# A change to a kernel

A Trainium2 kernel in raw Bass. Each change is traced through the code before it is run; then its result is given, and at the end why.

## The inputs

From the reference program:

~~~python
D_MODEL = 1024
BATCH = 1
SEQ = 128
DEPTH = 1
DEC_BATCH = 1
DEC_SEQ = 512
PAST_LEN = 256
GRID_W = 64
RET_HEADS = 4
RET_KD = D_MODEL // 8
RET_VD = D_MODEL // 4
RET_CHUNK = 128
DIFF_HEADS = 8
DIFF_HD = D_MODEL // 16
Q_BLOCK = 128
ROPE_BASE = 10000.0
N_GROUPS = 4
EXPERTS_PER_GROUP = 8
N_EXPERTS = N_GROUPS * EXPERTS_PER_GROUP
EXPERT_TOP_K = 2
EXPERT_FF = D_MODEL // 4
NORM_EPS = 1e-6
RET_QK_W = RET_HEADS * RET_KD
RET_V_W = RET_HEADS * RET_VD
DIFF_QK_W = DIFF_HEADS * 2 * DIFF_HD
DIFF_V_W = DIFF_HEADS * 2 * DIFF_HD
IN_WIDTHS = (RET_QK_W, RET_QK_W, RET_V_W, RET_V_W, DIFF_QK_W, DIFF_QK_W, DIFF_V_W, D_MODEL, D_MODEL)
IN_SPLITS = tuple(sum(IN_WIDTHS[:i + 1]) for i in range(len(IN_WIDTHS) - 1))
IN_W = sum(IN_WIDTHS)
kernel_name = 'hybrid_retention_diffattn_hmoe_diffusion_step'
F32 = jnp.float32
~~~

The reference program's inputs, by name, type and shape:

~~~text
x_prompt: float32 [1, 128, 1024]
x_sample: float32 [1, 512, 1024]
cache_diff_k: float32 [1, 1, 256, 8, 2, 64]
cache_diff_v: float32 [1, 1, 256, 8, 128]
state_ret_fwd: float32 [1, 1, 4, 128, 256]
state_ret_bwd: float32 [1, 1, 4, 128, 256]
c: float32 [1, 1024]
c_ctx: float32 [1024]
w_ada: float32 [1, 1024, 6144]
b_ada: float32 [1, 6144]
norm1_g: float32 [1, 1024]
norm2_g: float32 [1, 1024]
w_in: float32 [1, 1024, 8192]
ret_decay_fwd: float32 [1, 4]
ret_decay_bwd: float32 [1, 4]
ret_norm_g: float32 [1, 1024]
diff_lambda_q1: float32 [1, 64]
diff_lambda_k1: float32 [1, 64]
diff_lambda_q2: float32 [1, 64]
diff_lambda_k2: float32 [1, 64]
diff_subln_g: float32 [1, 128]
w_ret_o: float32 [1, 1024, 1024]
w_diff_o: float32 [1, 1024, 1024]
w_o: float32 [1, 1024, 1024]
router_group_w: float32 [1, 1024, 4]
router_group_b: float32 [1, 4]
router_expert_w: float32 [1, 1024, 32]
router_expert_b: float32 [1, 32]
moe_w_gate: float32 [1, 32, 1024, 256]
moe_w_up: float32 [1, 32, 1024, 256]
moe_w_down: float32 [1, 32, 256, 1024]
final_norm_g: float32 [1024]
~~~

## The kernel

This version passes the check below. Parts that the changes do not touch are left out, as marked.

~~~python
from contextlib import ExitStack
import numpy as np
import concourse.bass as bass
from concourse import mybir
F32 = mybir.dt.float32
F32R = mybir.dt.float32r
I32 = mybir.dt.int32
U32 = mybir.dt.uint32
ALU = mybir.AluOpType
ACT = mybir.ActivationFunctionType
AXX = mybir.AxisListType.X
P = 128
D = 1024
KC = D // P
NT = 5
PT = NT - 1
N512 = 512
N256 = 256
RH, RK, RV = 4, 128, 256
AH, DH = 8, 64
CTX = 256
KEYS = 512 + CTX
GRP, EPG, NE, FF = 4, 8, 32, 256
BLK = 64
PAIRS = NE // 2
OVER = 20
SLOTS = (NE + OVER) * BLK
NPAIR = (NE + OVER) // 2
EPS = 1e-6
BIG = 1e30
# ... lines 31 to 51 left out
    at, off = 0, {}
# ... lines 53 to 66 left out
    at, roff = 0, {}
# ... lines 68 to 71 left out
def build(nc, a, o, coff, roff, nconst, nroute):
    ctx = ExitStack()
    with ctx:
        sem_names = {}
        def sem(name):
            s = ctx.enter_context(nc.semaphore(name))
            sem_names[name] = s
            return s
        def sb(name, shape, dt=F32):
            return ctx.enter_context(nc.sbuf_tensor(name, shape, dt))
        KB = 256
        arena_base = -(-nc.sbuf_base // 32) * 32
        arena = sb("arena", [P, 198 * KB])
        def at(kb, n, kb_end=None):
            v = arena[:, int(kb * KB):int(kb * KB) + n]
            return v
        def split_at(name, kb, k, n, dt=F32R):
            return nc.alloc_sbuf_tensor_at(name, [P, k, n], dt, offset=arena_base + int(kb * 1024))
        def tiles(kb, t, n):
            return at(kb, t * n).rearrange("p (t n) -> p t n", t=t)
        setup_n = coff["ident"][0]
        const, const0 = sb("const", [P, nconst - setup_n]), at(20, setup_n)
        def C(k):
            lo, hi = coff[k]
            return const0[:, lo:hi] if lo < setup_n else const[:, lo - setup_n:hi - setup_n]
        dq, dk, dv = tiles(0, NT, N512), tiles(10, NT, N512), tiles(20, NT, N512)
# ... lines 98 to 105 left out
        for kind, whole_kb, high_kb in (("h", 158, 118), ("o", 138, 118), ("od", 118, 178), ("m", 178, 138)):
            left[kind] = (split_at(kind + "_whole", whole_kb, NT, D, F32), split_at(kind + "_high", high_kb, NT, D),
                          split_at(kind + "_low", whole_kb, NT, D))
        rv, gd_t = tiles(138, NT, D), tiles(138, NT, D)
        xn = tiles(0, NT, D)
        merge = tiles(158, NT, D)
        od = tiles(178, NT, D)
        states_b = tiles(178, 4, D)
        ret = tiles(178, NT, D)
        state_f, state_out = at(50, D), tiles(54, 2, D)
        rqT, rkT = at(62, N512), at(64, N512)
        qf, qb = at(66, N512), at(68, N512)
        sm, ks = at(70, N512), tiles(72, 2, N512)
        square_t = at(76, D)
        qz = [tiles(50 + 4 * i, 2, N512) for i in range(2)]
        kT = [at(58 + 3.5 * i, KEYS + P) for i in range(2)]
        qzp = [at(65 + i, 2 * P).rearrange("p (c n) -> p c n", c=2) for i in range(2)]
        probs = at(67, 2 * KEYS).rearrange("p (c n) -> p c n", c=2)
        mixed = at(73, KEYS)
        mixedT = [at(76 + 3 * i, KEYS) for i in range(2)]
        ada_place = [at(kb, 4 * N512) for kb in (178, 186, 138, 146, 118, 126, 158, 166)]
        ada_slot = lambda i: i if i < KC else i % 2
        ada_turn = lambda i: 1 if i < KC else (i - KC) // 2 + 2
        bias_rows, mod_rows = tiles(50, 3, N512), tiles(56, 3, N512)
        rows = at(62, P)
        rows_t = at(62.5, P)
        ccol = at(63, KC * 32).rearrange("p (k m) -> p k m", k=KC)
        lam_in = at(64, 4 * DH).rearrange("p (v n) -> p v n", v=4)
        decay_e = at(65, 8 * P).rearrange("p (h n) -> p h n", h=8)
# ... lines 135 to 143 left out
        R = lambda k: route[:, roff[k][0]:roff[k][1]]
# ... lines 145 to 156 left out
        def scratch(n):
            v = at(scr_at[0], n)
            scr_at[0] += -(-n // 8) / 32
            return v
# ... lines 161 to 199 left out
        kd, cd = sb("kd", [P, 8]), sb("cd", [P, 8])
        lam_s, neg_lam = sb("lam_s", [P, 2]), sb("neg_lam", [P, 1])
        ret_mask = sb("ret_mask", [P, RH, P])
        q_dec = sb("q_dec", [P, 8, P])
        bn_s, bn_a = sb("bn_s", [P, RH, 6]), sb("bn_a", [P, RH, 2])
        var_e, ret_rstd = sb("var_e", [P, RH]), sb("ret_rstd", [P, RH])
        mx, neg_mx = sb("mx", [P, 2]), sb("neg_mx", [P, 2, 2])
        den, rden, coef = sb("den", [P, 2, 2]), sb("rden", [P, 2, 2]), sb("coef", [P, 2])
        od_ss, od_rstd = sb("od_ss", [P, NT, AH]), sb("od_rstd", [P, NT, AH])
        ps = ctx.enter_context(nc.psum_tensor("ps", [P, 8, N512], F32))
        B = lambda i: ps[:, i, :]
        psf = ps[:].rearrange("p b n -> p (b n)")
        score = [psf[:, 2 * N512:2 * N512 + KEYS], psf[:, 2 * N512 + KEYS:2 * N512 + 2 * KEYS]]
        h2_dram = nc.dram_tensor("h2_rows", [NT * P, D], F32).ap()
        gates_dram = nc.dram_tensor("gates", [2, P, NT, D], F32).ap()
        y_dram = nc.dram_tensor("y_rows", [SLOTS, D], F32).ap()
        mod_dram = nc.dram_tensor("mod_rows_dram", [2, 6 * D], F32).ap()
        w_in = a["w_in"][0]
        off = dict(rq=0, rk=512, rv0=1024, rv1=1536, rg0=2048, rg1=2560, dq0=3072, dq1=3584, dk0=4096,
                   dk1=4608, dv0=5120, dv1=5632, gr0=6144, gr1=6656, gd0=7168, gd1=7680)
        SECTIONS = ["rq", "rk", "rv0", "rv1", "dq0", "dk0", "dv0", "rg0", "rg1", "gr0", "gr1", "gd0", "gd1", "dq1", "dk1", "dv1",
                    "wr0", "wr1", "wd0", "wd1", "wo0", "wo1"]
        UNITS = [(s, hh) for s in SECTIONS for hh in range(2)]
        unit_at = {u: i for i, u in enumerate(UNITS)}
        LEFT = lambda s: {"wr": "o", "wd": "od", "wo": "m"}.get(s[:2], "h")
        def section_source(s, hh):
            if s in off:
                m, c = w_in, off[s]
            else:
                m = {"wr": a["w_ret_o"], "wd": a["w_diff_o"], "wo": a["w_o"]}[s[:2]][0]
                c = 512 * int(s[2])
            return m[:, c + N256 * hh:c + N256 * (hh + 1)].rearrange("(k p) n -> p k n", p=P)
        plan = []
        dense = []
        def put_dense(*item):
            plan.append(("dense", len(dense)))
            dense.append(item)
        def emit(item):
            if item[0] in ("cv", "split"):
                plan.append(item)
            else:
                put_dense(*item)
        def unit(s, hh):
            out = []
            i = unit_at[(s, hh)]
            for t in range(NT):
                out.append(("mm", s, t, hh))
                if t == 2 and i + 1 < len(UNITS):
                    out.append(("cv", i + 1))
            return out
        def section(s):
            return unit(s, 0) + unit(s, 1)
        def transposed(what, t):
            return [x for half in range(2) for x in (("T4", what, t, half), ("split", what, t, half))]
        def with_left(what, items):
            out = transposed(what, 0) + transposed(what, 1)
            for item in items:
                out.append(item)
                if item[0] == "mm" and item[2] + 2 < NT:
                    out += transposed(what, item[2] + 2)
            return out
# ... lines 261 to 268 left out
        UPDATES = [("b", 3), ("b", 2), ("b", 1), ("f", PT), ("b", PT), ("f", 0), ("f", 1), ("f", 2)]
# ... lines 270 to 297 left out
        def prep(h, i):
            put_dense("T4", "prep", h, i)
# ... lines 300 to 357 left out
        def final_engine(n):
            kind, what = dense[n][0], dense[n][1]
            if kind == "T4":
                return "A" if what == "prep" or n % 2 == 0 else "D"
            return "D" if what[:2] in ("rg", "wr", "wd", "wo") else "A"
# ... lines 363 to 404 left out
        RET = [PT, 0, 1, 2, 3]
# ... lines 406 to 409 left out
        act_set, dve_set, pool_set, pe_set = sem("act_set"), sem("dve_set"), sem("pool_set"), sem("pe_set")
# ... lines 411 to 415 left out
        pe_u, u_read, u_keys = sem("pe_u"), sem("u_read"), sem("u_keys")
        pe_rt, rt_read, q_scaled = sem("pe_rt"), sem("rt_read"), sem("q_scaled")
        pe_sc, sc_masked, pe_o, o_read = sem("pe_sc"), sem("sc_masked"), sem("pe_o"), sem("o_read")
        o_stats, o_rstd, o_normed = sem("o_stats"), sem("o_rstd"), sem("o_normed")
        pe_scores, max_ready, exp_done, mixed_ready = sem("pe_scores"), sem("max_ready"), sem("exp_done"), sem("mixed_ready")
# ... lines 421 to 423 left out
        pe_at, at_read, pe_pv, pv_read = sem("pe_at"), sem("at_read"), sem("pe_pv"), sem("pv_read")
# ... lines 425 to 449 left out
        def wait_freed(eng, n):
            e, v = freed[n]
            eng.wait_ge(freed_a if e == "A" else freed_d, v)
        def free(ins, n):
            ins.then_inc(freed_a if freed[n][0] == "A" else freed_d, 1)
        @block.sync
        def _(sp):
# ... lines 457 to 465 left out
            def load_ada(i):
                if i >= KC:
                    sp.wait_ge(pe_ada, i - 1 if i >= KC + 2 else i - KC + 1)
                r, k = divmod(i, KC)
                sp.dma_start(ada_place[ada_slot(i)], a["w_ada"][0][k * P:(k + 1) * P, 2048 * r:2048 * r + 2048]).then_inc(ld_ada[ada_slot(i)], 16)
            def load_w(i):
                if i >= 2:
                    sp.wait_ge(pe_dense, end_of[i - 2] + 1)
                sp.dma_start(w_raw[i % 2], section_source(*UNITS[i])).then_inc(ld_w[i % 2], 16)
# ... lines 475 to 503 left out
            def fill_out():
                for i in range(OVER * BLK // (NT * P)):
                    r0 = NE * BLK + i * NT * P
                    sp.dma_start(y_dram[r0:r0 + NT * P, :].rearrange("(p k) n -> p (k n)", k=NT),
                                 left["h"][1][:].bitcast(F32).rearrange("p t n -> p (t n)")).then_inc(st_fill, 16)
            def state_out_dma(i):
                sp.wait_ge(u_read, 2 * (3 + i) + 2)
                sp.dma_start(o[("out_ret_f", "out_ret_b")[i]][0, 0].rearrange("h d e -> d h e"),
                             state_out[:, i, :].rearrange("p (h e) -> p h e", h=RH)).then_inc(st_ret, 16)
            def keys_out(half):
                c0 = N512 * half
                wait_freed(sp, where[("mm", f"dk{half}", PT)])
                sp.dma_start(o["out_k"][0, 0].rearrange("t h c d -> t (h c d)")[:, c0:c0 + N512], dk[:, PT, :]).then_inc(st_kv[half], 16)
            def values_out(half):
                c0 = N512 * half
                wait_freed(sp, where[("mm", f"dv{half}", PT)])
                sp.dma_start(o["out_v"][0, 0].rearrange("t h d -> t (h d)")[:, c0:c0 + N512], dv[:, PT, :]).then_inc(st_kv[half], 16)
            def gate_out(n):
                _, s, t, hh = dense[n]
                v = spill_at[dense[n][1:]]
                c0 = N512 * int(s[2]) + N256 * hh
                wait_freed(sp, n)
                sp.dma_start(gates_dram[0 if s[:2] == "gr" else 1, :, t, c0:c0 + N256], gate_t[:, v % 4, :]).then_inc(st_gate[v % 4], 16)
            def load_gate(v):
                _, s, t, hh = dense[wr_items[v]]
                c0 = N512 * int(s[2]) + N256 * hh
                if v >= 4:
                    wait_freed(sp, wr_items[v - 4])
                sp.dma_start(gate_t[:, v % 4, :], gates_dram[0, :, t, c0:c0 + N256]).then_inc(ld_gr[v % 4], 16)
            def load_ctx(half):
                c0 = N512 * half
                sp.dma_start(ctx_k, a["cache_diff_k"][0, 0].rearrange("(t p) h c d -> p t (h c d)", p=P)[:, :, c0:c0 + N512]).then_inc(ld_ctx[half], 16)
                sp.dma_start(ctx_v, a["cache_diff_v"][0, 0].rearrange("(t p) h d -> p t (h d)", p=P)[:, :, c0:c0 + N512]).then_inc(ld_ctx[half], 16)
            def residual():
                sp.wait_ge(pe_pv, 40)
                wait_freed(sp, wr_items[-1])
                sp.wait_ge(st_ret, 16 * 2)
                sp.wait_ge(st_kv[0], 16 * 2)
                sp.wait_ge(st_kv[1], 16 * 2)
                for t in range(NT):
                    src = a["x_prompt"][0] if t == PT else a["x_sample"][0][t * P:(t + 1) * P, :]
                    sp.dma_start(x1[:, t, :], src).then_inc(ld_x1, 16)
                for s in range(2):
                    sp.dma_start(g1_rows[:, s, :], mod_dram[s, 2 * D:3 * D].partition_broadcast(P)).then_inc(ld_g1, 16)
            def load_gate_up(e, slot):
                for g, w in enumerate((a["moe_w_gate"], a["moe_w_up"])):
                    sp.dma_start(w_gu[slot][:, :, g, :], w[0, e].rearrange("(k p) f -> p k f", p=P)).then_inc(ld_gu[slot], 16)
            def load_down(e, slot):
                sp.dma_start(w_dn[slot], a["moe_w_down"][0, e].rearrange("(k p) n -> p k n", p=P)).then_inc(ld_dn[slot], 16)
            def load_expert(e, slot):
                load_gate_up(e, slot)
                load_down(e, slot)
            for e in plan:
# ... lines 557 to 564 left out
                elif e[0] == "ret_end":
                    sp.wait_ge(pe_rt, NT)
                    sp.wait_ge(u_keys, len(UPDATES))
                    load_ctx(0)
                    fill_out()
# ... lines 570 to 580 left out
                elif e[0] == "dense":
# ... lines 582 to 595 left out
                    if n == last_of["dv1"]:
                        for x in st_gate:
                            sp.wait_ge(x, 16 * len(spill_at) // 4)
                        for v in range(4):
                            load_gate(v)
# ... lines 601 to 627 left out
            def pair_io(p, par, into=None):
                if into:
                    sp.wait_ge(pe_gu, p + 1)
                    for i in range(2):
                        load_gate_up(into[0] + i, into[1] + i)
                    sp.wait_ge(pe_dn, p + 1)
                    for i in range(2):
                        load_down(into[0] + i, into[1] + i)
                sp.wait_ge(y_a, p + 1)
                sp.wait_ge(y_d, p + 1)
                sp.dma_start(y_dram[bass.ds(p * P, P), :], y_out[:, par, :]).then_inc(st_y[par], 16)
# ... lines 639 to 682 left out
        def _(pe):
            ident = C("ident")
            pe.wait_ge(ld_const, 32)
            pe.wait_ge(dve_set, 1)
            pe.transpose(B(7)[:, 0:41], rows[0:41, :], ident[0:41, 0:41]).then_inc(pe_set, 1)
            def ada(r, k):
                i = r * KC + k
                pe.wait_ge(ld_ada[ada_slot(i)], 16 * ada_turn(i))
                if k == 0:
                    pe.wait_ge(dve_set, 2)
                    if r:
                        pe.wait_ge(ada_rows, r)
                for j in range(4):
                    mm = pe.matmul(B(7)[32 * j:32 * j + 32, :], ccol[:, k, :], ada_place[ada_slot(i)][:, j * N512:(j + 1) * N512],
                                   start=(k == 0), stop=(k == KC - 1))
                mm.then_inc(pe_ada, 1)
            def mod_columns(r):
                pe.wait_ge(ada_rows, r + 1)
                if r:
                    pe.wait_ge(mod_cols, r)
                for m in range(4):
                    mm = pe.transpose(B(2)[:, m * P:(m + 1) * P], mod_rows[:, r, m * P:(m + 1) * P], ident)
                mm.then_inc(pe_modT, 1)
# ... lines 706 to 759 left out
            def update(e):
# ... lines 761 to 764 left out
                if ub:
                    pe.wait_ge(u_read, ub)
                if b == 4 and sc:
                    pe.wait_ge(sc_masked, sc)
# ... lines 769 to 773 left out
            def router_transposes(t):
                pe.wait_ge(h2_ready, t + 1)
                if t:
                    pe.wait_ge(h2_read, t)
                else:
                    pe.wait_ge(at_read, len(steps))
                for k in range(KC):
                    mm = pe.transpose(B(5 + k // 4)[:, (k % 4) * P:(k % 4 + 1) * P], h2[t % 2][:, k * P:(k + 1) * P], ident)
                mm.then_inc(pe_h2, 1)
            def logits_of(t):
                if t == 0:
                    pe.wait_ge(ld_route, 16 * 6)
                    pe.wait_ge(mixed_ready, len(steps))
                pe.wait_ge(h2_read, t + 1)
                for k in range(KC):
                    mm = pe.matmul(B(2)[:, t * 36:(t + 1) * 36], h2T[:, k, t * P:(t + 1) * P], rw[:, k, :],
                                   start=(k == 0), stop=(k == KC - 1), skip_group_check=True)
                mm.then_inc(pe_logits, 1)
            n_rt = n_sc = n_o = 0
            for e in plan:
# ... lines 794 to 817 left out
                elif e[0] == "SC":
                    n_sc += 1
                    pe.wait_ge(rt_read, n_sc)
                    pe.wait_ge(u_read, order[e][0])
                    if n_sc > 1:
                        pe.wait_ge(sc_masked, n_sc - 1)
# ... lines 824 to 827 left out
                elif e[0] == "O":
# ... lines 829 to 831 left out
                    if n_o > 1:
                        pe.wait_ge(o_read, n_o - 1)
                    if t != PT:
                        pe.wait_ge(q_scaled, t + 1)
                        pe.wait_ge(ld_state, 32)
                        pe.wait_ge(u_read, 6 if t == 0 else 10 + 2 * t)
                    for h in range(RH):
                        out = B(5 + h // 2)[:, (h % 2) * RV:(h % 2 + 1) * RV]
# ... lines 840 to 846 left out
                    mm.then_inc(pe_o, 1)
                elif e[0] == "S":
                    s = e[1]
                    h, t = steps[s]
                    if t == 0:
                        wait_freed(pe, where[("T4", "prep", h, 2)])
                    if s:
                        pe.wait_ge(exp_done, 2 * s)
                    else:
                        pe.wait_ge(sc_masked, NT)
                        pe.wait_ge(rt_read, NT)
                        pe.wait_ge(u_read, 2 * len(UPDATES))
                    for c in range(2):
                        q = qz[h % 2][:, c, t * P:(t + 1) * P] if t < PT else qzp[h % 2][:, c, :]
                        spans = [(0, 512), (512, 768)] if c == 0 else [(0, 256), (256, 768)]
                        if t == PT:
                            spans = [(0, P)]
                        for lo, hi in spans:
                            keys = kT[h % 2][:, lo:hi] if t < PT else kT[h % 2][:, KEYS:KEYS + P]
                            mm = pe.matmul(score[c][:, lo:hi], q, keys, start=True, stop=True, skip_group_check=True)
                    mm.then_inc(pe_scores, 1)
                elif e[0] == "AT":
                    s = e[1]
                    h, t = steps[s]
                    pe.wait_ge(mixed_ready, s + 1)
                    if s:
                        pe.wait_ge(at_read, s)
                    else:
                        pe.wait_ge(o_read, NT)
                    for k in range(6 if t < PT else 1):
                        mm = pe.transpose(B(5 + k // 4)[:, (k % 4) * P:(k % 4 + 1) * P], mixed[:, k * P:(k + 1) * P], ident)
                    mm.then_inc(pe_at, 1)
                elif e[0] == "PV":
                    s = e[1]
                    h, t = steps[s]
                    c0 = P * (h % 4)
                    pe.wait_ge(at_read, s + 1)
                    if s:
                        pe.wait_ge(pv_read, s)
                    else:
                        pe.wait_ge(u_read, 2 * len(UPDATES))
                    if t == 0:
                        wait_freed(pe, where[("mm", f"dv{h // 4}", PT)])
                    if t == PT:
                        mm = pe.matmul(B(7)[:, 0:P], mixedT[s % 2][:, 0:P], dv[:, PT, c0:c0 + P], start=True, stop=True)
                    else:
                        for k in range(6):
                            v = dv[:, k, c0:c0 + P] if k < 4 else ctx_v[:, k - 4, c0:c0 + P]
                            mm = pe.matmul(B(7)[:, 0:P], mixedT[s % 2][:, k * P:(k + 1) * P], v, start=(k == 0), stop=(k == 5))
                    mm.then_inc(pe_pv, 1)
            pe.wait_ge(route_d, 3)
            pe.matmul(B(3)[:, 0:NT * NE], R("before"), e_any.rearrange("p t n -> p (t n)"), start=True, stop=True)
            pe.matmul(B(4)[:, 0:NT * NE], R("ones"), e_any.rearrange("p t n -> p (t n)"), start=True, stop=True).then_inc(pe_rank, 1)
            pe.wait_ge(route_d, 4)
            for x in range(2 * NT):
                mm = pe.matmul(B(5)[:, 0:NPAIR], hot_pos[:, x, :], val_pair[:, x, :], start=(x == 0), stop=(x == 2 * NT - 1))
            mm.then_inc(pe_table, 1)
            def gathered(slot):
                for k in range(KC):
                    mm = pe.transpose(B(k // 4)[:, (k % 4) * P:(k % 4 + 1) * P], xg[:, slot, k * P:(k + 1) * P], ident)
                return mm
            def gate_up(slot, e0, bank_at):
                for k in range(KC):
                    for i in range(2):
                        mm = pe.matmul(B(bank_at)[BLK * i:BLK * (i + 1), :], xgT[slot][:, k, BLK * i:BLK * (i + 1)],
                                       w_gu[e0 + i][:, k, :, :].rearrange("p g f -> p (g f)"), start=(k == 0), stop=(k == KC - 1))
                return mm
            def hidden(slot):
                for k in range(2):
                    mm = pe.transpose(B(4)[:, k * P:(k + 1) * P], act_a[:, slot, k * P:(k + 1) * P], ident)
                return mm
            def down(slot, e0):
                for n in range(2):
                    for k in range(2):
                        for i in range(2):
                            mm = pe.matmul(B(5 + n)[BLK * i:BLK * (i + 1), :], act_aT[slot][:, k, BLK * i:BLK * (i + 1)],
                                           w_dn[e0 + i][:, k, n * N512:(n + 1) * N512], start=(k == 0), stop=(k == 1))
                return mm
            def pair_gathered(p, par, turn):
                pe.wait_ge(ld_xg[par], 16 * turn + 16)
                pe.wait_ge(xt_read, p)
                gathered(par).then_inc(pe_xt, 1)
# ... lines 929 to 974 left out
        def _(act):
            chain = [0]
            def link(ins):
                chain[0] += 1
                ins.then_inc(act_chain, 1)
                act.wait_ge(act_chain, chain[0])
            act.wait_ge(ld_small, 16 * 16)
            act.activation(rows_t[0:16, :], rows[0:16, :], ACT.Tanh, scale=0.5).then_inc(act_set, 1)
            for t in range(NT):
                if t == 0:
                    act.wait_ge(ld_x, 16 * NT)
                else:
                    act.wait_ge(ssq_ready, t)
                act.activation(square_t, xn[:, t, :], ACT.Square, accum_out=ssq[:, t:t + 1]).then_inc(ssq_ready, 1)
            act.wait_ge(dve_set, 3)
            act.activation(dec_e[:], dec_n[:], ACT.Exp, scale=-1.0).then_inc(act_set, 1)
            act.wait_ge(dve_set, 4)
            act.activation(dec_e[:], dec_n[:], ACT.Ln).then_inc(act_set, 1)
            act.wait_ge(dve_set, 5)
            act.wait_ge(ld_const, 32)
            for h in range(8):
# ... lines 996 to 1000 left out
            act.activation(lam_s[:], lam_s[:], ACT.Exp).then_inc(act_set, 1)
            def scale_copy(dst, src, s, b=None):
                if b is None:
                    return act.activation(dst, src, ACT.Copy, scale=s)
                return act.activation(dst, src, ACT.Identity, scale=s, bias=b)
            def dense_item(n):
                item = dense[n]
                src = B(n % 2)
                if item[0] == "T4":
                    if freed[n][0] != "A":
                        return
                    _, what, t, half = item
                    act.wait_ge(pe_dense, n + 1)
                    if what == "prep":
                        h, i = t, half
                        if i == 0:
                            if h < 2:
                                act.wait_ge(dve_set, 8)
                            act.copy(qz[h % 2][0:DH, 0, :], src[0:DH, :])
                            ins = act.copy(qz[h % 2][DH:P, 1, :], src[DH:P, :])
                        elif i == 1:
                            ins = act.copy(kT[h % 2][:, 0:512], src)
                        else:
                            act.copy(kT[h % 2][:, 512:KEYS + P], src[:, 0:3 * P])
                            act.copy(qzp[h % 2][0:DH, 0, :], src[0:DH, 3 * P:4 * P])
                            ins = act.copy(qzp[h % 2][DH:P, 1, :], src[DH:P, 3 * P:4 * P])
                    else:
                        s = 1 if t == PT else 0
                        if what == "h":
                            act.wait_ge(dve_set, 7)
                            for k in range(4):
                                kk = 4 * half + k
                                ins = scale_copy(left["h"][0][:, t, kk * P:(kk + 1) * P], src[:, k * P:(k + 1) * P],
                                                 mul1[:, kk, s:s + 1], modc[:, kk, s:s + 1])
                        elif what == "o":
                            for k in range(4):
                                kk = 4 * half + k
                                ins = scale_copy(left["o"][0][:, t, kk * P:(kk + 1) * P], src[:, k * P:(k + 1) * P], cols[:, 16 + kk:17 + kk])
# ... lines 1039 to 1052 left out
                if kind == "rg":
                    u = gate_at[item[1:]] - 1
                    if u == 0:
                        act.wait_ge(pe_rt, NT)
                        act.wait_ge(u_keys, len(UPDATES))
                    if u >= 2:
                        act.wait_ge(gate_done, u - 1)
                    act.activation(gate_t[:, u % 2, :], src, ACT.Tanh, scale=0.5).then_inc(tanh_done, 1)
                    return
                if kind in ("gr", "gd"):
                    v = spill_at[item[1:]]
                    if v == 0:
                        act.wait_ge(gate_done, len(gate_at))
                    if v >= 4:
                        act.wait_ge(st_gate[v % 4], 16 * (v // 4))
# ... lines 1068 to 1072 left out
                if s == "dq0" and t == 0:
                    act.wait_ge(dve_set, 6)
                dst = {"rq": rq, "rk": rk, "rv": rv, "dq": dq, "dk": dk, "dv": dv}[kind]
                c0 = N256 * hh + (N512 * int(s[2]) if kind == "rv" else 0)
                free(act.copy(dst[:, t, c0:c0 + N256], src), n)
            def high_part(what, t, half):
                wait_freed(act, where[("T4", what, t, half)])
                if what == "o" and t == 0 and half == 0:
                    act.wait_ge(st_fill, 16 * 2)
                c = slice(N512 * half, N512 * (half + 1))
                act.copy(left[what][1][:, t, c], left[what][0][:, t, c]).then_inc(x_rounded, 1)
            for e in plan:
                if e[0] == "dense":
# ... lines 1086 to 1088 left out
                elif e[0] == "Q":
                    t = e[1]
                    act.wait_ge(x1_ready, x1_done[t])
                    if t:
                        act.wait_ge(st_sq2, t)
                    act.activation(psf[:, 3 * N512:5 * N512], x1[:, t, :], ACT.Square, accum_out=ssq[:, t:t + 1]).then_inc(st_sq2, 1)
                elif e[0] == "R":
                    t = e[1]
# ... lines 1097 to 1100 left out
                elif e[0] == "cv":
                    i = e[1]
                    act.wait_ge(ld_w[i % 2], 16 * (i // 2 + 1))
                    act.copy(w_hi[i % 2][:], w_raw[i % 2]).then_inc(w_rounded, 1)
                elif e[0] == "RT":
                    i = RET.index(e[1])
# ... lines 1107 to 1114 left out
                    act.copy(rqT, B(2))
                    act.copy(rkT, B(3)).then_inc(rt_read, 1)
                elif e[0] == "O":
                    i = RET.index(e[1])
                    act.wait_ge(pe_o, i + 1)
                    act.copy(ret[:, e[1], 0:N512], B(5))
                    act.copy(ret[:, e[1], N512:D], B(6)).then_inc(o_read, 1)
                elif e[0] == "S":
                    s = e[1]
                    h, t = steps[s]
                    n = KEYS if t < PT else P
                    act.wait_ge(max_ready, s + 1)
                    if s:
                        act.wait_ge(mixed_ready, s)
                    for c in range(2):
                        act.activation(probs[:, c, 0:n], score[c][:, 0:n], ACT.Exp, bias=neg_mx[:, s % 2, c:c + 1],
                                       scale=DH ** -0.5, accum_out=den[:, s % 2, c:c + 1]).then_inc(exp_done, 1)
                elif e[0] == "AT":
                    s = e[1]
                    act.wait_ge(pe_at, s + 1)
                    if steps[s][1] < PT:
                        act.copy(mixedT[s % 2][:, 0:N512], B(5))
                        act.copy(mixedT[s % 2][:, N512:KEYS], B(6)[:, 0:CTX]).then_inc(at_read, 1)
                    else:
                        act.copy(mixedT[s % 2][:, 0:P], B(5)[:, 0:P]).then_inc(at_read, 1)
                elif e[0] == "PV":
                    s = e[1]
                    h, t = steps[s]
                    act.wait_ge(pe_pv, s + 1)
                    if s == 0:
                        act.wait_ge(pe_o, NT)
                    scale_copy(od[:, t, h * P:(h + 1) * P], B(7)[:, 0:P], rden[:, s % 2, 0:1])
                    act.activation(B(7)[:, P:2 * P], B(7)[:, 0:P], ACT.Square, scale=rden[:, s % 2, 0:1],
                                   accum_out=od_ss[:, t, h:h + 1]).then_inc(pv_read, 1)
            act.wait_ge(route_d, 1)
            act.activation(g_diff, g_diff, ACT.Exp).then_inc(route_a, 1)
            act.wait_ge(route_d, 2)
            act.activation(e_x, e_x, ACT.Exp).then_inc(route_a, 1)
            def pair(p, par):
                act.wait_ge(pe_xt, p + 1)
                for i in range(2):
                    ins = act.copy(xgT[par][:, 4 * i:4 * i + 4, :], B(i).rearrange("p (k n) -> p k n", k=4))
                ins.then_inc(xt_read, 1)
            def pair_gate(p, par):
                act.wait_ge(pe_gu, p + 1)
                act.activation(act_t[:, par, :], B(2 + par)[:, 0:FF], ACT.Tanh, scale=0.5).then_inc(gu_tanh, 1)
            def pair_hidden(p, par):
                act.wait_ge(pe_aT, p + 1)
                act.copy(act_aT[par], B(4)[:, 0:2 * P].rearrange("p (k n) -> p k n", k=2)).then_inc(aT_read, 1)
            def pair_rows(p, par, turn, first=False):
                act.wait_ge(pe_dn, p + 1)
                if not first:
                    act.wait_ge(st_y[par], 16 * turn)
                act.copy(y_out[:, par, 0:N512], B(5)).then_inc(y_a, 1)
            def whole(p, par, turn, first=False, last=False):
                pair_gate(p, par)
                if not last:
                    pair(p + 1, 1 - par)
                pair_hidden(p, par)
                pair_rows(p, par, turn, first=first)
# ... lines 1175 to 1186 left out
            with act.If(n_over > 0):
                with act.Fori(0, OVER // 2) as j:
                    with act.If(n_over > 2 * j):
# ... lines 1190 to 1193 left out
                        act.wait_ge(ov_gu, j + 1)
                        act.activation(act_t[:, 0, :], B(2)[:, 0:FF], ACT.Tanh, scale=0.5).then_inc(ov_tanh, 1)
                        act.wait_ge(ov_aT, j + 1)
                        act.copy(act_aT[0], B(4)[:, 0:2 * P].rearrange("p (k n) -> p k n", k=2)).then_inc(ov_ar, 1)
                        act.wait_ge(ov_dn, j + 1)
                        act.copy(y_out[:, 0, 0:N512], B(5)).then_inc(ov_ya, 1)
                    with act.Else():
                        act.nop()
            with act.Else():
                act.nop()
            def first_rows(t):
                act.wait_ge(ld_y[t], 32)
                act.activation(y1[:, t, :], y1[:, t, :], ACT.Copy, scale=w_tok[:, 0, t:t + 1]).then_inc(y_scaled, 1)
            first_rows(0)
            for t in range(NT):
                if t + 1 < NT:
                    first_rows(t + 1)
                act.wait_ge(y_used, t + 1)
                act.activation(y1[:, t, :], x1[:, t, :], ACT.Square, accum_out=ssq[:, t:t + 1]).then_inc(fin_sq, 1)
        @block.vector
        def _(dve):
            chain = [0]
            def link(ins):
                chain[0] += 1
                ins.then_inc(dve_chain, 1)
                dve.wait_ge(dve_chain, chain[0])
            n_set = [0]
            def setp(ins):
                n_set[0] += 1
                ins.then_inc(dve_set, 1)
                dve.wait_ge(dve_set, n_set[0])
            dve.memset(ccol, 0.0)
            dve.memset(neg_half[:], -0.5)
# ... lines 1227 to 1255 left out
            def ada_rows_out(r):
                dve.wait_ge(pe_ada, (r + 1) * KC)
                if r == 0:
                    dve.wait_ge(ld_small, 16 * 16)
                dve.tensor_tensor(mod_rows[:, r, :], B(7), bias_rows[:, r, :], ALU.add).then_inc(ada_rows, 1)
                dve.wait_ge(pe_modT, r + 1)
                dst = modc[:, 16 * r:16 * r + 16, :].rearrange("p (j m) s -> p m j s", m=4)
                src = B(2).rearrange("p (m j x) -> p m j x", m=4, j=4)[:, :, :, 0:2]
                dve.tensor_copy(dst, src).then_inc(mod_cols, 1)
# ... lines 1265 to 1354 left out
            def low_part(what, t, half):
                dve.wait_ge(x_rounded, split_n[(what, t, half)])
                c = slice(N512 * half, N512 * (half + 1))
                whole, high, low = left[what]
                dve.tensor_tensor(low[:, t, c], whole[:, t, c], high[:, t, c].bitcast(F32), ALU.subtract).then_inc(x_split, 1)
# ... lines 1360 to 1376 left out
            for e in plan:
# ... lines 1378 to 1390 left out
                elif e[0] == "U":
# ... lines 1392 to 1397 left out
                    if t == PT:
                        i = 0 if dirn == "f" else 1
                        if i == 0 and half == 0:
                            dve.wait_ge(st_mod, 16 * 8)
                        dve.tensor_copy(state_out[:, i, half * N512:(half + 1) * N512], B(b)).then_inc(u_read, 1)
                    else:
                        for i in range(2):
# ... lines 1405 to 1408 left out
                            ins = dve.scalar_tensor_tensor(out=new[:, h * RV:(h + 1) * RV], in0=old[:, h * RV:(h + 1) * RV],
                                                           scalar=cd[:, dcol:dcol + 1], in1=B(b)[:, i * RV:(i + 1) * RV],
                                                           op0=ALU.mult, op1=ALU.add)
                        ins.then_inc(u_read, 1)
                        dve.wait_ge(u_read, n_read)
                elif e[0] == "SC":
                    i = RET.index(e[1])
# ... lines 1416 to 1420 left out
                elif e[0] == "O":
                    t = e[1]
                    i = RET.index(t)
                    dve.wait_ge(o_read, i + 1)
                    if i:
                        dve.wait_ge(o_normed, i)
# ... lines 1427 to 1429 left out
                    for h in range(RH):
                        ins = dve.bn_aggr(bn_a[:, h, :], bn_s[:, h, :])
                    link(ins)
                    dve.tensor_scalar(var_e[:], bn_a[:, :, 1], EPS, None, ALU.add).then_inc(o_stats, 1)
                    dve.wait_ge(o_rstd, i + 1)
                    for h in range(RH):
                        ins = dve.tensor_scalar(ret[:, t, h * RV:(h + 1) * RV], ret[:, t, h * RV:(h + 1) * RV],
                                                bn_a[:, h, 0:1], ret_rstd[:, h:h + 1], ALU.subtract, ALU.mult)
                    ins.then_inc(o_normed, 1)
                elif e[0] == "ret_end":
                    dve.wait_ge(pe_o, NT)
                    dve.wait_ge(st_ret, 32)
                    for i in range(2):
                        dve.memset(qz[i][DH:P, 0, :], 0.0)
                        dve.memset(qz[i][0:DH, 1, :], 0.0)
                        dve.memset(qzp[i][DH:P, 0, :], 0.0)
                        ins = dve.memset(qzp[i][0:DH, 1, :], 0.0)
                    setp(ins)
                elif e[0] == "S":
                    s = e[1]
                    h, t = steps[s]
                    n = KEYS if t < PT else P
                    dve.wait_ge(pe_scores, s + 1)
                    dve.tensor_reduce(mx[:, 0:1], score[0][:, 0:n], AXX, ALU.max)
                    link(dve.tensor_reduce(mx[:, 1:2], score[1][:, 0:n], AXX, ALU.max))
                    dve.tensor_scalar(neg_mx[:, s % 2, :], mx[:], -DH ** -0.5, None, ALU.mult).then_inc(max_ready, 1)
                    dve.wait_ge(exp_done, 2 * s + 2)
                    if s >= 2:
                        dve.wait_ge(pv_read, s - 1)
                    link(dve.reciprocal(rden[:, s % 2, :], den[:, s % 2, :]))
                    link(dve.scalar_tensor_tensor(out=coef[:, s % 2:s % 2 + 1], in0=rden[:, s % 2, 1:2], scalar=neg_lam[:],
# ... lines 1461 to 1469 left out
            def ramp_row(ap, lead=NE):
                return ap.unsqueeze(1).to_broadcast([P, lead, ap.shape[1]])
            def over_last(ap, n):
                return ap.unsqueeze(2).to_broadcast([P, ap.shape[1], n])
            def ramp(name, lead):
                r = R(name)
                return r.unsqueeze(1).to_broadcast([P, lead, r.shape[1]])
# ... lines 1477 to 1484 left out
            def first_hit(eq, values, top, idx, onehot, ramp_n):
                n = ramp_n
                rr = R("ramp32")[:, 0:n].unsqueeze(1).to_broadcast([P, NT, n])
                link(dve.tensor_tensor(eq, values, over_last(top, n), ALU.is_equal))
                link(dve.scalar_tensor_tensor(out=eq, in0=eq, scalar=-100.0, in1=rr, op0=ALU.mult, op1=ALU.add))
                link(dve.tensor_reduce(idx, eq, AXX, ALU.min))
                link(dve.tensor_scalar(idx, idx, 100.0, None, ALU.add))
                link(dve.tensor_tensor(onehot, rr, over_last(idx, n), ALU.is_equal))
# ... lines 1493 to 1523 left out
            def pick(dst, table):
                for k in range(2):
                    ins = dve.tensor_tensor(prod[:, k, :, :], hot[:, k, :, :], table, ALU.mult)
                link(ins)
                link(dve.tensor_reduce(dst.rearrange("p (k t) -> p k t", k=2), prod, AXX, ALU.add))
# ... lines 1529 to 1541 left out
            link(dve.tensor_tensor(cmp_p, over_last(slot, NPAIR - 1), ramp("x128", 2 * NT), ALU.is_ge))
# ... lines 1543 to 1557 left out
            def silu_up(src, par, wait, done):
                ins = dve.scalar_tensor_tensor(out=act_s[:, par, :], in0=act_t[:, par, :], scalar=1.0, in1=src[:, 0:FF],
                                               op0=ALU.add, op1=ALU.mult)
                ins.then_inc(wait[0], 1)
                dve.wait_ge(wait[0], wait[1])
                dve.scalar_tensor_tensor(out=act_a[:, par, :], in0=act_s[:, par, :], scalar=0.5, in1=src[:, FF:2 * FF],
                                         op0=ALU.mult, op1=ALU.mult).then_inc(done, 1)
            def pair_rows(p, par, turn, first=False):
                dve.wait_ge(pe_dn, p + 1)
                if not first:
                    dve.wait_ge(st_y[par], 16 * turn)
                dve.tensor_copy(y_out[:, par, N512:D], B(6)).then_inc(y_d, 1)
            def pair(p, par, turn, first=False):
                dve.wait_ge(gu_tanh, p + 1)
                silu_up(B(2 + par), par, (gu_half, p + 1), gu_act)
                pair_rows(p, par, turn, first=first)
# ... lines 1574 to 1594 left out
            def last(t):
                dve.wait_ge(fin_rstd, t + 1)
                if t >= 2:
                    dve.wait_ge(st_fin[t % 2], 16 * (t // 2))
                dve.scalar_tensor_tensor(out=fin_t[:, t % 2, :], in0=x1[:, t, :], scalar=rstd[:, t:t + 1], in1=fin_row,
                                         op0=ALU.mult, op1=ALU.mult).then_inc(fin_ready, 1)
            dve.wait_ge(ld_fin, 16 * 3)
            def add(t):
                dve.wait_ge(y_gated, t + 1)
                dve.tensor_tensor(x1[:, t, :], x1[:, t, :], y1[:, t, :], ALU.add).then_inc(y_used, 1)
# ... lines 1605 to 1616 left out
        def _(pool):
            chain = [0]
            def link(ins):
                chain[0] += 1
                ins.then_inc(pool_chain, 1)
                pool.wait_ge(pool_chain, chain[0])
            pool.wait_ge(ssq_ready, NT)
            link(pool.tensor_scalar(msq[:], ssq[:], 1.0 / D, EPS, ALU.mult, ALU.add))
            pool.wait_ge(dve_set, 1)
            pool.tensor_tensor(rstd[:], msq[:], neg_half[:, 0:NT], ALU.pow).then_inc(rstd_ready, 1)
            def keys(u):
                dirn, t = UPDATES[u]
                if u == 0:
                    pool.wait_ge(dve_set, 6)
                    pool.wait_ge(mod_cols, 3)
                    pool.wait_ge(st_mod, 16 * 8)
                wait_freed(pool, where[("mm", "rv1", PT)])
                if u >= 2:
                    pool.wait_ge(pe_u, 2 * (u - 1))
                k0 = 0 if dirn == "f" else 4
                pool.tensor_tensor(ks[:, u % 2, :].rearrange("p (h n) -> p h n", h=RH), rk[:, t, :].rearrange("p (h n) -> p h n", h=RH),
                                   kd[:, k0:k0 + 4].unsqueeze(2).to_broadcast([P, RH, P]), ALU.mult).then_inc(u_keys, 1)
            seen = set()
            for e in plan:
# ... lines 1641 to 1659 left out
                elif e[0] == "H":
                    h = e[1]
                    c = slice(h * P, (h + 1) * P)
                    pool.wait_ge(pv_read, NT * (h + 1))
                    link(pool.tensor_scalar(od_ss[:, :, h], od_ss[:, :, h], 1.0 / P, EPS, ALU.mult, ALU.add))
                    link(pool.tensor_tensor(od_rstd[:, :, h], od_ss[:, :, h], neg_half[:, 0:NT], ALU.pow))
                    pool.tensor_tensor(od[:, :, c], od[:, :, c], od_rstd[:, :, h].unsqueeze(2).to_broadcast([P, NT, P]),
                                       ALU.mult).then_inc(od_scaled, 1)
            def inverse_root(t, done):
                link(pool.tensor_scalar(msq[:, t:t + 1], ssq[:, t:t + 1], 1.0 / D, EPS, ALU.mult, ALU.add))
                pool.tensor_tensor(rstd[:, t:t + 1], msq[:, t:t + 1], neg_half[:, 0:1], ALU.pow).then_inc(done, 1)
# ... lines 1671 to 1707 left out
_INS = ["x_prompt", "x_sample", "cache_diff_k", "cache_diff_v", "state_ret_fwd", "state_ret_bwd", "c", "c_ctx", "w_ada",
# ... lines 1709 to 1712 left out
_OUTS = [("out_p", (1, 128, D)), ("out_s", (1, 512, D)), ("out_k", (1, 1, 128, AH, 2, DH)), ("out_v", (1, 1, 128, AH, 2 * DH)),
         ("out_ret_f", (1, 1, RH, RK, RV)), ("out_ret_b", (1, 1, RH, RK, RV))]
def kernel(**inputs):
    import concourse.bacc as bacc
    from concourse.bass_utils import run_bass_kernel_spmd
    nc = bacc.Bacc("TRN2", target_bir_lowering=False, num_devices=1)
    main, coff, route, roff = host_constants()
    arrays = {f"in_{n}": np.ascontiguousarray(inputs[n]) for n in _INS}
    arrays["in_const"], arrays["in_route"] = main, route
    a = {k[3:]: nc.dram_tensor(k, v.shape, F32, kind="ExternalInput").ap() for k, v in arrays.items()}
    o = {n: nc.dram_tensor(n, shape, F32, kind="ExternalOutput").ap() for n, shape in _OUTS}
    build(nc, a, o, coff, roff, main.shape[1], route.shape[1])
    r = run_bass_kernel_spmd(nc, [arrays], core_ids=[0])
    return tuple(r.results[0][n] for n, _ in _OUTS)
~~~

## The check

Each version is built for the chip and then run in the instruction-level simulator with its race detector on. The run must end, and the outputs must be finite and agree with the reference within bounds. A version can fail by a data race, a semaphore race, a deadlock, NaN or inf, wrong values, a read of memory that it has not written, or a refusal by the build. The simulator fills memory that was never written with NaN and refuses most reads of bytes that still belong to an earlier tile.

## Change 1, to the kernel above

~~~diff
--- before.py
+++ after.py
@@ -117,9 +117,8 @@
         qf, qb = at(66, N512), at(68, N512)
         sm, ks = at(70, N512), tiles(72, 2, N512)
         square_t = at(76, D)
-        qz = [tiles(50 + 4 * i, 2, N512) for i in range(2)]
+        qT = [at(50 + 2.5 * i, N512 + P) for i in range(2)]
         kT = [at(58 + 3.5 * i, KEYS + P) for i in range(2)]
-        qzp = [at(65 + i, 2 * P).rearrange("p (c n) -> p c n", c=2) for i in range(2)]
         probs = at(67, 2 * KEYS).rearrange("p (c n) -> p c n", c=2)
         mixed = at(73, KEYS)
         mixedT = [at(76 + 3 * i, KEYS) for i in range(2)]
@@ -856,14 +855,12 @@
                         pe.wait_ge(sc_masked, NT)
                         pe.wait_ge(rt_read, NT)
                         pe.wait_ge(u_read, 2 * len(UPDATES))
-                    for c in range(2):
-                        q = qz[h % 2][:, c, t * P:(t + 1) * P] if t < PT else qzp[h % 2][:, c, :]
-                        spans = [(0, 512), (512, 768)] if c == 0 else [(0, 256), (256, 768)]
-                        if t == PT:
-                            spans = [(0, P)]
-                        for lo, hi in spans:
-                            keys = kT[h % 2][:, lo:hi] if t < PT else kT[h % 2][:, KEYS:KEYS + P]
-                            mm = pe.matmul(score[c][:, lo:hi], q, keys, start=True, stop=True, skip_group_check=True)
+                    spans = [(0, 0, 512), (1, 0, 256), (1, 256, 768), (0, 512, 768)] if t < PT else [(0, 0, P), (1, 0, P)]
+                    for c, lo, hi in spans:
+                        r = slice(c * DH, (c + 1) * DH)
+                        keys = kT[h % 2][r, lo:hi] if t < PT else kT[h % 2][r, KEYS:KEYS + P]
+                        mm = pe.matmul(score[c][:, lo:hi], qT[h % 2][r, t * P:(t + 1) * P], keys,
+                                       start=True, stop=True, skip_group_check=True)
                     mm.then_inc(pe_scores, 1)
                 elif e[0] == "AT":
                     s = e[1]
@@ -1016,14 +1013,12 @@
                         if i == 0:
                             if h < 2:
                                 act.wait_ge(dve_set, 8)
-                            act.copy(qz[h % 2][0:DH, 0, :], src[0:DH, :])
-                            ins = act.copy(qz[h % 2][DH:P, 1, :], src[DH:P, :])
+                            ins = act.copy(qT[h % 2][:, 0:N512], src)
                         elif i == 1:
                             ins = act.copy(kT[h % 2][:, 0:512], src)
                         else:
                             act.copy(kT[h % 2][:, 512:KEYS + P], src[:, 0:3 * P])
-                            act.copy(qzp[h % 2][0:DH, 0, :], src[0:DH, 3 * P:4 * P])
-                            ins = act.copy(qzp[h % 2][DH:P, 1, :], src[DH:P, 3 * P:4 * P])
+                            ins = act.copy(qT[h % 2][:, N512:N512 + P], src[:, 3 * P:4 * P])
                     else:
                         s = 1 if t == PT else 0
                         if what == "h":
@@ -1439,12 +1434,8 @@
                 elif e[0] == "ret_end":
                     dve.wait_ge(pe_o, NT)
                     dve.wait_ge(st_ret, 32)
-                    for i in range(2):
-                        dve.memset(qz[i][DH:P, 0, :], 0.0)
-                        dve.memset(qz[i][0:DH, 1, :], 0.0)
-                        dve.memset(qzp[i][DH:P, 0, :], 0.0)
-                        ins = dve.memset(qzp[i][0:DH, 1, :], 0.0)
-                    setp(ins)
+                    n_set[0] += 1
+                    dve.sem_inc(dve_set, 1)
                 elif e[0] == "S":
                     s = e[1]
                     h, t = steps[s]
~~~

### Trace

1. The diff, hunk by hunk.
 - Layout: `qz` (50-54, 54-58 KB) and `qzp` (65-66, 66-67 KB) go. `qT` comes, two tiles of 640 floats at 50 and 52.5 KB.
 - PE `S`: the K=128 matmuls on zero-padded queries become K=64 matmuls on partitions 0-63 (c=0) and 64-127 (c=1), in a new order over `score` (PSUM banks 2, 3, 4).
 - ACT prep: the half copies become one whole copy for i=0 and one for i=2.
 - DVE `ret_end`: eight memsets and `setp` become `n_set[0] += 1` and `dve.sem_inc(dve_set, 1)`.

2. Addresses. `at(kb, n)` starts at float `kb * 256`: 50 gives 12800 and 52.5 gives 13440. 640 floats are 2.5 KB, so `qT[0]` is 50-52.5 and `qT[1]` is 52.5-55. `kT` starts at 58. The two tiles touch neither each other nor `kT`, and the arena does not grow.

3. Who held 50-55 before? `state_f` held 50-54 and `state_out` starts at 54; `bias_rows` is from setup. Can ACT overwrite them too early? ACT waits `dve_set, 8` at i=0 for h=0 and h=1. That increment follows `dve.wait_ge(pe_o, NT)` and `dve.wait_ge(st_ret, 32)`. The DMAs reading `state_out` raise `st_ret` by 16 each, so 32 means both have landed. `RET` ends with t=3, and its `O` waits for `u_read` at 10 + 2*3 = 16, which equals 2 * 8 updates. So `pe_o` = 5 implies that every DVE state update has completed, and that PE has finished its state reads. The chain DVE update, `u_read`, PE, `pe_o`, DVE sequencer, `dve_set`, ACT is complete.

4. Is the bare increment safe? The Trainium skill's PSUM page warns that a sequencer increment is no completion signal for earlier engine work. Here no engine work has to be signalled by it: the removed memsets were the only fresh DVE writes, and the older ones are covered through `u_read` and `pe_o`. The two waits stand in front of it in the same stream.

5. Could this increment meet another wait on `dve_set`? Each earlier `setp` waits for its own value, so the first seven have arrived before the eighth is issued. `n_set[0] += 1` keeps the Python count in step for any later `setp`. Waits for 1 to 7 are unaffected, and ACT's wait for 8 still has its one source.

6. Prep contents. Transposing four 128-column blocks of head h gives partition c*64+d and column t*P+token. i=0 writes `qT[:, 0:512]` from `src`, whose four blocks fill 512 columns. i=2 writes `kT[:, 512:896]` from `src[:, 0:384]` and `qT[:, 512:640]` from `src[:, 384:512]`, the same source block that fed `qzp`. Trips: t=0 reads 0:128, t=2 reads 256:384, t=PT=4 reads 512:640. All 640 columns are written on all 128 partitions before use. `S` at t=0 waits for `("T4", "prep", h, 2)` to be freed; `final_engine` gives every prep to "A", and ACT's queue is strict FIFO. The end of `dense_item` is partly left out, but `ins` is still the last copy of each branch.

7. Reuse at h=2. `qT[0]` is overwritten after ACT's `wait_ge(pe_dense, n + 1)`. Is head 0's last read done? Plan construction is left out, but the first write to slot h%2 happens at i=0 exactly as for `qz`, and the prompt columns are written at i=2 exactly as for `qzp`. No write was moved to an earlier prep item, so the old distance holds.

8. Values. The old c=0 query had zeros on partitions 64-127, so its product equalled the 64-row product of partitions 0-63; likewise c=1. Dropping the zero rows changes nothing numerically. No read of the removed zeros remains in the printed code.

9. Operand legality. c=1 takes `qT[64:128, 128 columns]` and `kT[64:128, lo:hi]`: both start at partition 64, a legal row position, with K=64 and M=128, output from partition 0. The call passes no tile position. The kernel already relies on inferred column positions (`B(7)[32 * j:32 * j + 32, :]`). The Trainium skill's tensor engine page says the row position follows the operands' SBUF start, and these agree.

10. Banks. `score[0]` is floats 1024-1791: bank 2 and bank 3 columns 0-255. `score[1]` is 1792-2559: bank 3 columns 256-511 and bank 4. The order for t<PT is:
 - m1: c=0, bank 2, N=512
 - m2: c=1, bank 3, N=256
 - m3: c=1, bank 4, N=512
 - m4: c=0, bank 3, N=256
 No output crosses a bank. All 768 columns of both scores are written. For PT, m1 writes bank 2 and m2 writes bank 3 columns 256-383, which are different banks.

11. Do m2 and m4 collide? They come from different row tiles and share bank 3 in all four quadrants. The Trainium skill's PSUM page says such simultaneous writes raise a collision and that software must keep them apart. No semaphore stands between m2 and m4. m3 does: it uses the same row tile as m2, so it streams only after m2 has streamed, and the tensor engine page states that matmuls start and end in program order. m4 starts no earlier than m3, thus after m2's stream, and m2's writes precede m4's by that order. Neighbouring pairs m1/m2, m2/m3 and m3/m4 all use different banks. The old order would have put the two bank-3 writes next to each other; this one does not. What remains is whether the race detector demands a semaphore across row tiles; the printed code cannot settle that.

12. Accumulation bits. m4's `start=True` clears bank 3's bits after m2, but clears no data, and nothing accumulates onto m2's columns afterwards. m2's result survives.

13. Completion. `mm.then_inc(pe_scores, 1)` sits on m4, whose row tile differs from m3's and whose N is shorter. Can DVE read bank 4 early? The tensor engine page says a single increment on the last concurrent matmul is sound, since completion follows program order. Between steps, `wait_ge(exp_done, 2 * s)` puts both ACT reads of step s-1 before m1; those reads follow `max_ready`, hence the DVE reads. Step 0 keeps its waits on `sc_masked`, `rt_read` and `u_read`. Dense matmuls in between use banks 0 and 1.

14. Weighing. Layout, values, the `dve_set` count and the lifetimes close. The riskiest access is m4 into bank 3 after m2 from the other row tile; m3 between them, together with in-order matmul execution, closes it, with no semaphore. The forecast is a pass; if it fails, the failure most likely comes as a PSUM conflict reported on bank 3.

Verdict before the run: it passes the check (chance of passing: 70 in 100).

### Result

The version failed with a data race.

~~~text
PsumBankConflict: PSUM bank conflict (core 0): PE WRITE(ps) and the earlier PE WRITE(ps) both use PSUM bank 3, partitions 0-31, and nothing orders them: the earlier instruction is PE instruction #2507 and engine PE is only synchronized with PE instructions through #2505. PSUM collision: two Tensor Engine matmuls from different row tiles (stationary operands at SBUF partitions 64 and 0, tiling mode 64x128) write the same PSUM bank quadrant (partitions 0-127 and 0-127) without ordering. The PE array runs different row tiles of one tiling mode concurrently; on trn2 this is NRT error 1004 (PSUM_COLLISION) at 4 or more fp32 columns per matmul and silently wrong sums at 1-2 columns.
Prior Instruction I-3444 :  PE Matmult out=[dt.float32@ps_set+1792:[[4096, 128], [1, 256]]] in=[dt.float32@arena_set+3258880:[[50688, 64], [1, 256]], dt.float32@arena_set+3256832:[[50688, 64], [1, 128]]] start_tensor_calc=True stop_tensor_calc=True tile_size=(64, 128) tile_position=(64, 0) 
Current Instruction I-3446 :  PE Matmult out=[dt.float32@ps_set+1536:[[4096, 128], [1, 256]]] in=[dt.float32@arena_set+15360:[[50688, 64], [1, 256]], dt.float32@arena_set+12800:[[50688, 64], [1, 128]]] start_tensor_calc=True stop_tensor_calc=True tile_size=(64, 128) tile_position=(0, 0)  update:S[pe_scores]++1
~~~

## Trying a fix

The prior write, PE #2507, has output offset 1792: `score[1][:, 0:256]`, bank 3 columns 256-511, on row tile 64. The current write, offset 1536, is `score[0][:, 512:768]`, bank 3 columns 0-255, on row tile 0. Stationary offset 12800 is `qT[0]` column 0, so this is head 0, t=0. The change's K=64 slices made the row tiles; K=128 had only one. Step 11 named the pair but took the matmul between them as separation. PE is synchronized only through #2505, and queue order does not order two row tiles. The repair chosen here makes PE wait for the completion of the earlier bank-3 write. Separate banks would need four, while 0-1 and 5-7 have other users. The PT step writes banks 2 and 3 once each; no other printed matmul pair has this slip.

~~~diff
--- before.py
+++ after.py
@@ -422,4 +422,5 @@
         st_gate, ld_gr, ld_gd = [sem(f"st_gate{i}") for i in range(4)], [sem(f"ld_gr{i}") for i in range(4)], sem("ld_gd")
         pe_at, at_read, pe_pv, pv_read = sem("pe_at"), sem("at_read"), sem("pe_pv"), sem("pv_read")
+        pe_row_tile = sem("pe_row_tile")
         od_scaled, x1_ready = sem("od_scaled"), sem("x1_ready")
         st_mod, st_ret, st_kv = sem("st_mod"), sem("st_ret"), [sem("st_kv0"), sem("st_kv1")]
@@ -858,8 +859,12 @@
                     spans = [(0, 0, 512), (1, 0, 256), (1, 256, 768), (0, 512, 768)] if t < PT else [(0, 0, P), (1, 0, P)]
                     for c, lo, hi in spans:
+                        if (c, hi) == (0, KEYS):
+                            pe.wait_ge(pe_row_tile, sum(x[1] < PT for x in steps[:s + 1]))
                         r = slice(c * DH, (c + 1) * DH)
                         keys = kT[h % 2][r, lo:hi] if t < PT else kT[h % 2][r, KEYS:KEYS + P]
                         mm = pe.matmul(score[c][:, lo:hi], qT[h % 2][r, t * P:(t + 1) * P], keys,
                                        start=True, stop=True, skip_group_check=True)
+                        if (c, hi) == (1, N256):
+                            mm.then_inc(pe_row_tile, 1)
                     mm.then_inc(pe_scores, 1)
                 elif e[0] == "AT":
~~~

Each step with t < PT adds one increment on the first bank-3 matmul, and the last matmul waits for exactly the number of such steps so far. The increment precedes its wait in PE order, so no deadlock follows; the next increment comes after that wait. PT steps match neither condition. The remaining risks are one more semaphore against the limit, and a later fault at slot reuse for head 2 or at the bare `sem_inc`. A pass is expected. Chance of passing: 87 in 100.

The patched version passed the check.

The run confirms the cure under the check: the wait orders the two bank 3 writes, and the run shows no further fault. The patched version was not run on a chip. It keeps the K=64 split and gives up the possible overlap of the last matmul with the first bank 3 write. The layout is another place to mend: `score[1]` could start at bank 4, if bank 5's users in attention moved and the waits followed.

## Why change 1 failed

The rule comes from the Trainium skill's PSUM page: different row tiles must not write one bank at the same time, and software must order them. Before the change every score matmul had K=128, so the halves of a shared bank were written from one row tile and queue order was enough. The collision is real on trn2; whether these two matmuls, one apart, would overlap on a chip was not run.

The trace in hindsight. Step 11 went wrong. It found the pair, then took the start and end of matmuls in program order as an ordering between row tiles. The same tensor engine page shows row tiles starting about 4 ns apart and running together, and the PSUM page leaves their synchronisation to software. That m3 waits for m2's stream is a timing inference, and m2's drain into PSUM may still overlap m4. The fault could be read in the code before the run: one bank written by slices `0:64` and `64:128`, with no semaphore between.

Step 11 also left the detector's demand open, although the warning that it cited already required ordering, and step 14 then weighed the open point as a pass. Step 10's bank arithmetic was right, and the patched version keeps that order of matmuls and adds the missing wait.

To carry over. When a K=128 matmul is split into K=64 halves on different SBUF partitions, list the PSUM banks and 32-partition quadrants each row tile writes. A quadrant of a bank that two row tiles of one tiling mode write needs a wait or an explicit drain between the writes, or the writes need separate banks or quadrants, or one row tile; between two row tiles, issue order and an intervening matmul do not suffice for the check.
